# A change to a kernel

A Trainium2 kernel in Tile. Each change is traced through the code before it is run; then its result is given, and at the end why.

## The inputs

From the reference program:

~~~python
D_MODEL = 1024
BATCH = 1
SEQ = 1024
DEPTH = 1
CHUNK = 64
N_MEM = 256
EPS = 1e-6
ROPE_THETA = 10000.0
NEG = -1e30
A_HEADS = 4
A_DK = 64
A_DV = 2 * A_DK
A_QK_W = A_HEADS * 2 * A_DK
A_WIDTH = A_HEADS * A_DV
Q_BLOCK = 128
B_HEADS = 8
B_DH = 64
B_WIDTH = B_HEADS * B_DH
B_LEFT_CHUNKS = 8
B_MAX_REL = 256
X_HEADS = 4
X_DH = D_MODEL // X_HEADS
D_FF = -(-(8 * D_MODEL) // (3 * 256)) * 256
OFF_QA = 0
OFF_KA = OFF_QA + A_QK_W
OFF_VA = OFF_KA + A_QK_W
OFF_QB = OFF_VA + A_WIDTH
OFF_KB = OFF_QB + B_WIDTH
OFF_VB = OFF_KB + B_WIDTH
OFF_GA = OFF_VB + B_WIDTH
OFF_GB = OFF_GA + D_MODEL
IN_COLS = OFF_GB + D_MODEL
kernel_name = "hybrid_diffattn_chunkband_memxattn_swiglu"
_drawn_inputs = setup_inputs
def setup_inputs(seed: int = 0) -> dict:
    key = jax.random.key(seed)
    ks = jax.random.split(key, 24)
    nrm = lambda k, shape, sc: jax.random.normal(k, shape, jnp.float32) * sc
    gain = lambda k, shape: 1.0 + 0.05 * jax.random.normal(k, shape, jnp.float32)
    L = DEPTH
    return {
        "x": nrm(ks[0], (BATCH, SEQ, D_MODEL), 1.0),
        "mem": nrm(ks[1], (BATCH, N_MEM, D_MODEL), 1.0),
        "norm_mix_g": gain(ks[2], (L, D_MODEL)),
        "w_in": nrm(ks[3], (L, D_MODEL, IN_COLS), D_MODEL ** -0.5),
        "lam_q1": nrm(ks[4], (L, A_DK), 0.1),
        "lam_k1": nrm(ks[5], (L, A_DK), 0.1),
        "lam_q2": nrm(ks[6], (L, A_DK), 0.1),
        "lam_k2": nrm(ks[7], (L, A_DK), 0.1),
        "subln_g": gain(ks[8], (L, A_DV)),
        "rel_bias": nrm(ks[9], (L, B_HEADS, 2 * B_MAX_REL + 1), 0.1),
        "w_up_a": nrm(ks[10], (L, A_WIDTH, D_MODEL), A_WIDTH ** -0.5),
        "w_up_b": nrm(ks[11], (L, B_WIDTH, D_MODEL), B_WIDTH ** -0.5),
        "w_out": nrm(ks[12], (L, D_MODEL, D_MODEL), D_MODEL ** -0.5),
        "norm_cross_g": gain(ks[13], (L, D_MODEL)),
        "norm_mem_g": gain(ks[14], (L, D_MODEL)),
        "w_cq": nrm(ks[15], (L, D_MODEL, D_MODEL), D_MODEL ** -0.5),
        "w_ckv": nrm(ks[16], (L, D_MODEL, 2 * D_MODEL), D_MODEL ** -0.5),
        "w_co": nrm(ks[17], (L, D_MODEL, D_MODEL), D_MODEL ** -0.5),
        "norm_ffn_g": gain(ks[18], (L, D_MODEL)),
        "w_gate_up": nrm(ks[19], (L, D_MODEL, 2 * D_FF), D_MODEL ** -0.5),
        "w_down": nrm(ks[20], (L, D_FF, D_MODEL), D_FF ** -0.5),
        "norm_final_g": gain(ks[21], (D_MODEL,)),
    }
def setup_inputs(seed=0):
    import zlib
    import numpy as np
    out = dict(_drawn_inputs(seed))
    spreads = {}
    factors = {'lam_k1': 4.019,
     'lam_q2': 4.261,
     'rel_bias': 8.0,
     'norm_cross_g': 8.0,
     'norm_mem_g': 7.287,
     'norm_ffn_g': 8.0}
    for name, (base, spread) in spreads.items():
        noise = np.random.default_rng([zlib.crc32(name.encode()), seed]).standard_normal(out[name].shape)
        drawn = base * np.exp(spread * noise) if base else spread * noise
        out[name] = __import__('jax').numpy.asarray(drawn.astype(out[name].dtype))
    for name, factor in factors.items():
        out[name] = (out[name] * factor).astype(out[name].dtype)
    return out
~~~

## The kernel

This version passes the check below. Parts that the changes do not touch are left out, as marked.

~~~python
from contextlib import ExitStack
import numpy as np
import concourse.bass as bass
import concourse.tile as tile
from concourse import mybir
from concourse.masks import make_identity
F32 = mybir.dt.float32
F32R = mybir.dt.float32r
BF16 = mybir.dt.bfloat16
AF = mybir.ActivationFunctionType
ALU = mybir.AluOpType
AX = mybir.AxisListType
P = 128
S = 1024
D = 1024
NT = S // P
KT = D // P
HALF = 512
NMEM = 256
DFF = 2816
FT = DFF // P
# ... lines 22 to 28 stand in the diff
BW = (0.5, 0.9, 1.3, 1.3)
def build(tc, x, mem, wqk, wv, wg, wup, wout, wcq, wck, wcv, wco, wgu, wdn,
          bias, lamv, subln_g, g_mix, g_cross, g_mem, g_ffn, g_final, rope, out):
    nc = tc.nc
    pe, act, dve, pool, sp = nc.tensor, nc.scalar, nc.vector, nc.gpsimd, nc.sync
# ... lines 34 to 45 stand in the diff
    pool.memset(mhalf, -0.5)
    def acc_tile():
        return psum.tile([P, HALF], F32, name="acc", tag="acc", bufs=2)
    def big_tile():
        return psum.tile([P, 2, HALF], F32, name="s", tag="s", bufs=2)
    def tr_tile():
        return psum.tile([P, HALF], F32, name="tr", tag="tr", bufs=1)
    def av_tile():
        return psum.tile([P, HALF], F32, name="av", tag="av", bufs=1)
    def t1_tile(shape):
        return t1p.tile(shape, F32R, name="t1", tag="t1")
    def split(hi, lo, src, hi_eng, lo_eng):
        if hi_eng is act:
            act.copy(out=hi, in_=src)
        elif hi_eng is dve:
            dve.tensor_copy(out=hi, in_=src)
# ... lines 62 to 72 stand in the diff
        n = len(terms)
        for i, (lh, ll, rh, rl) in enumerate(terms):
            pe.matmul(acc, lh, rh, start=(i == 0), stop=False)
            pe.matmul(acc, ll, rh, start=False, stop=False)
            pe.matmul(acc, lh, rl, start=False, stop=(i == n - 1))
    def rstd_of(ss, n):
        ms = sm.tile([P, 1], F32, name="ms")
        pool.tensor_scalar(out=ms, in0=ss, scalar1=1.0 / n, scalar2=EPS, op0=ALU.mult, op1=ALU.add)
        r = sm.tile([P, 1], F32, name="rstd")
        pool.tensor_tensor(out=r, in0=ms, in1=mhalf, op=ALU.pow)
        return r
    def rms(xt, gbc, dst):
        ss = sm.tile([P, 1], F32, name="ss")
        act.activation(dst, xt, AF.Square, accum_out=ss)
        r = rstd_of(ss, D)
        dve.scalar_tensor_tensor(out=dst, in0=xt, scalar=r, in1=gbc, op0=ALU.mult, op1=ALU.mult)
    def norm_T(xt, gbc, xn, dst_of):
        rms(xt, gbc, xn)
        to_T(xn, dst_of)
    def to_T(xn, dst_of):
        for g in range(2):
            ps = (tr_tile if g == 0 else av_tile)()
# ... lines 95 to 109 stand in the diff
            h, o = divmod(tt, 4)
            return [self.t[k // 4, h, s][:, k % 4, o * P:(o + 1) * P] for s in range(2)]
    def proj_T(acc, w, src, h):
        prod(acc, [(w[:, 0, k * P:(k + 1) * P], w[:, 1, k * P:(k + 1) * P], *src.mov(k, h)) for k in range(KT)])
# ... lines 114 to 120 stand in the diff
            self.ahead = []
        def add(self, *jobs):
            self.q.extend(jobs)
        def first(self, *jobs):
            i = 1 if self.q and self.q[0].gen is not None else 0
            self.q[i:i] = jobs
        def step(self):
            j = self.q[0]
            if j.gen is None:
# ... lines 130 to 135 left out
            except StopIteration:
                j.done = True
                self.q.pop(0)
# ... lines 139 to 142 left out
        def need(self, *jobs):
            for j in jobs:
                while not j.done:
                    self.step()
        def drain(self):
            while self.q:
                self.step()
    class Job:
        def __init__(self, ws, fn):
            self.ws, self.fn, self.gen, self.done = ws, fn, None, False
# ... lines 153 to 156 left out
    class Units:
        def __init__(self, *srcs, hi_eng=act):
            self.srcs, self.t, self.hi_eng = srcs, None, hi_eng
# ... lines 160 to 171 left out
    feed = Feed()
    stage = []
    hT = HT(t1_tile)
    with tc.tile_pool(name="at", bufs=1, reuse_waits="tile") as at:
        stage[:] = [lambda: at.tile([P, HALF], F32, name="gst", tag="gst", bufs=2)]
        def v_jobs(g, nh, dv):
            ws = Units(wv[2 * g], wv[2 * g + 1], hi_eng=pool if g == 0 else act)
            vt = []
            def run(tt):
                def go(w):
                    if tt % 2 == 0:
                        vt.append(at.tile([P, 2, HALF], F32R, name="v", tag="v", bufs=4))
# ... lines 184 to 187 left out
                    dst = vt[tt // 2][:, tt % 2].rearrange("p (h s d) -> p s h d", s=2, d=dv)
# ... lines 189 to 199 left out
        class QK:
            def __init__(self, iq, ik, is_a):
                self.k = None
                self.q = {}
                uk, uq = Units(wqk[ik]), Units(wqk[iq])
                self.jobs = [Job(u, self.go(wh, h, is_a)) for h in range(2) for wh, u in (("k", uk), ("q", uq))]
            def go(self, which, h, is_a):
                def run(w):
                    acc = acc_tile()
                    yield from projT_steps(acc, w[0], hT, h)
                    hs = slice(h * HALF, (h + 1) * HALF)
# ... lines 211 to 219 left out
                    if is_a:
                        z = at.tile([P, HALF], F32, name="r1", tag="r1", bufs=2)
                        act.activation(z, acc, AF.Copy, scale=sc)
                        for b in range(4):
                            src, dst = b * 32, (b ^ 1) * 32
# ... lines 225 to 239 left out
            def scores(self, s, c, b, k0, nk):
# ... lines 241 to 244 left out
                for j in range(nb):
                    ks = self.k[:, c, k0 + j * w:k0 + (j + 1) * w]
# ... lines 247 to 249 left out
        class UnitA:
            def __init__(self, h, b, qk, v, vj):
                self.h, self.b, self.qk, self.v = h, b, qk, v
                self.pre_s = qk.jobs[:2] if b < 4 else qk.jobs
                self.pre_t = vj[:b + 1]
                self.weight = W0 + W1 * (b + 1) / 8
# ... lines 256 to 258 left out
                p = self.p = at.tile([P, 2, S], F32, name="pp", tag="pa", bufs=2)
# ... lines 260 to 275 left out
            def tr(self, k0):
# ... lines 277 to 281 left out
                pt = self.pt = at.tile([P, 2, HALF], F32R, name="pt", tag="pt", bufs=2)
# ... lines 283 to 314 left out
        class UnitB:
            def __init__(self, pair, c, j, qk, v, vj):
                self.pair, self.c, self.j, self.qk, self.v = pair, c, j, qk, v
                self.pre_s = qk.jobs[:2] if j < 2 else qk.jobs
                self.pre_t = vj[:2 * j + 2]
                self.weight = BW[j]
            def s(self):
# ... lines 322 to 329 left out
                pp = at.tile([P, 2, 640], F32, name="pb", tag="pa", bufs=2)
# ... lines 331 to 348 left out
            def tr(self, kt):
                j, ps = self.j, self.ps
                tr = tr_tile()
                pt = at.tile([P, 2, HALF], F32R, name="pt", tag="pt", bufs=2)
# ... lines 353 to 360 left out
                lo, hi = cells[0] * P, (cells[-1] + 1) * P
# ... lines 362 to 403 left out
        gbc = at.tile([P, D], F32, name="gbc", tag="yt", bufs=1)
        for tt in range(NT):
# ... lines 406 to 416 left out
        sp.dma_start(out=lv.rearrange("p a b -> p (a b)"), in_=lamv.partition_broadcast(P))
# ... lines 418 to 426 left out
        sp.dma_start(out=g08, in_=subln_g.partition_broadcast(P))
        pool.tensor_scalar(out=g08, in0=g08, scalar1=1.0 - LAM_INIT, scalar2=0.0, op0=ALU.mult, op1=ALU.add)
        cs = at.tile([P, 2, S], F32, name="cs", tag="cs", bufs=1)
        sp.dma_start(out=cs, in_=rope.rearrange("a p t -> p a t"))
# ... lines 431 to 437 left out
        def flush():
            nonlocal pend
            if pend:
                un, g, pt = pend
# ... lines 442 to 449 left out
        for n, (hi, u) in enumerate(flat):
            if u is heads[hi][0] and hi < 7:
                feed.first(*qks[hi + 1].jobs)
            if n + 1 < len(flat):
                nx = flat[n + 1][1]
                feed.need(*nx.pre_s)
                nx.s()
            if u is heads[hi][0] and hi % 2 == 0 and hi > 0:
                flush()
                feed.first(*vjs[hi // 2][0])
            gs = u.groups()
            for i, g in enumerate(gs):
                us = (FA if hi < 4 else FB) * u.weight / len(gs)
                step += 1
                feed.fill(us)
                ends(2)
                pt = u.tr(g)
                flush()
                if i == 0:
                    feed.need(*u.pre_t)
                pend = (u, g, pt)
# ... lines 471 to 525 stand in the diff
                for h in range(2):
                    hs = slice(h * HALF, (h + 1) * HALF)
                    prod(pp[:, h], [(w[:, 0, k * P:(k + 1) * P], w[:, 1, k * P:(k + 1) * P], ys[k][:, 0, hs], ys[k][:, 1, hs])
                                    for k in range(4 * i, 4 * i + 4)])
                dve.tensor_tensor(out=sg[i], in0=pp.rearrange("p a b -> p (a b)"), in1=sg[i], op=ALU.mult)
# ... lines 531 to 542 stand in the diff
            cnt[0] += 1
            return alt[cnt[0] % len(alt)]()
        def out_steps(sta, ws, n, cc, tt):
            acc = out_acc()
            yield from prod_steps(acc, [(*sta(k, tt), ws[k // 2][:, 0, (k % 2) * HALF:(k % 2 + 1) * HALF],
                                         ws[k // 2][:, 1, (k % 2) * HALF:(k % 2 + 1) * HALF]) for k in range(n)], 0.65)
            xr = xrow(tt)[:, cc * HALF:(cc + 1) * HALF]
            dve.tensor_tensor(out=xr, in0=xr, in1=acc, op=ALU.add)
        def add_out(*a):
            for _ in out_steps(*a):
                pass
# ... lines 554 to 570 stand in the diff
                split(kT[0][:, c], kT[1][:, c], acc[:, :NMEM], act, dve)
            return Job(Units(wck[c]), go)
        vps = {}
        def cv_job(cc, kg):
            def go(w):
# ... lines 576 to 582 stand in the diff
                    for i in range(2):
                        k = kg * 2 + i
                        lh, ll = (mT[s][:, k, mt * P:(mt + 1) * P] for s in range(2))
                        rh, rl = (w[:, s, i * HALF:(i + 1) * HALF] for s in range(2))
                        pe.matmul(pp[:, mt], lh, rh, start=(k == 0), stop=False)
                        pe.matmul(pp[:, mt], ll, rh, start=False, stop=False)
                        pe.matmul(pp[:, mt], lh, rl, start=False, stop=(k == KT - 1))
# ... lines 590 to 597 stand in the diff
                ws = [unit(wout[cc * 4 + kh * 2 + i]) for i in range(2)]
                if kh == 1 and cc == 0:
# ... lines 600 to 606 stand in the diff
                    add_out(lambda k, t: [mg[kh * 4 + k][:, s, t * P:(t + 1) * P] for s in range(2)], ws, 4, cc, tt)
                    if kh == 1 and cc == 1:
                        xn[tt] = row_tile()
                        rms(xrow(tt), gbc, xn[tt])
                        feed.fill(2.6)
                        if tt:
                            to_T(xn[tt - 1], h2.dst(tt - 1))
        feed.add(*(cv_job(cc, kg) for cc in range(2) for kg in range(4)))
        feed.fill(5)
        to_T(xn[NT - 1], h2.dst(NT - 1))
        feed.drain()
        qs, os_ = {}, {}
# ... lines 619 to 625 stand in the diff
                act.activation(q[:, 0, dt], acc, AF.Copy, scale=0.0625)
                dve.scalar_tensor_tensor(out=q[:, 1, dt], in0=acc, scalar=0.0625, in1=q[:, 0, dt].bitcast(F32),
                                         op0=ALU.mult, op1=ALU.subtract)
            return Job(Units(wcq[h * 2 + dt]), go)
        def o_sta(h):
            return lambda k, t: [os_[h + k // 2, t // 4][:, s, k % 2, (t % 4) * P:(t % 4 + 1) * P] for s in range(2)]
        def co_job(h, cc):
            def go(w):
                for tt in range(NT):
                    yield from out_steps(o_sta(h), w, 2, cc, tt)
            return Job(Units(wco[h * 2 + cc]), go)
        class UnitX:
            def __init__(self, h, hh):
                self.h, self.hh = h, hh
            def s(self):
                h, q = self.h, qs[self.h, self.hh]
                s = big_tile()
                sq = s.rearrange("p a (b m) -> p (a b) m", m=NMEM)
                for i in range(4):
                    ts = slice(i * P, (i + 1) * P)
# ... lines 646 to 652 stand in the diff
                rs = sm.tile([P, 4], F32, name="rs4")
                dve.reciprocal(rs, sums)
                for i in range(4):
# ... lines 656 to 668 stand in the diff
                for dt in range(2):
                    av = av_tile()
                    c0 = h * 256 + dt * P
                    prod(av, [(vm[0][:, kt, c0:c0 + P], vm[1][:, kt, c0:c0 + P], pts[kt][:, 0], pts[kt][:, 1]) for kt in range(2)])
                    split(o[:, 0, dt], o[:, 1, dt], av, act, dve)
                    feed.fill(1.3)
        alt[:] = [acc_tile]
        Q = {(h, hh): [q_job(h, hh, dt) for dt in range(2)] for h in range(4) for hh in range(2)}
        W = {h: [co_job(h, cc) for cc in range(2)] for h in range(2)}
        feed.add(*Q[0, 0])
        feed.drain()
        todo = []
        hq = {}
        def norms(n):
            while len(todo) > n:
                t, xn = todo.pop(0)
                half, o = divmod(t, 4)
                for g in range(2):
                    ps = (tr_tile if g == 0 else av_tile)()
# ... lines 688 to 699 stand in the diff
                    yield from out_steps(o_sta(2), w, 4, cc, tt)
                    if cc == 1:
# ... lines 702 to 708 stand in the diff
            return Job(Units(wco[4 + cc], wco[6 + cc]), go)
        for h in range(4):
            u0, u1 = UnitX(h, 0), UnitX(h, 1)
            u0.s()
            if 0 < h < 3:
                feed.add(*W[h - 1])
            feed.add(*Q[h, 1])
            feed.fill(26 if 0 < h < 3 else 6)
            if 0 < h < 3:
                feed.need(*W[h - 1])
            u0.t()
            feed.need(*Q[h, 1])
            u1.s()
            if h < 3:
                feed.add(*Q[h + 1, 0])
                feed.fill(6)
            else:
                feed.add(last_job(0, 0))
                feed.fill(8)
            u1.t()
            feed.drain()
# ... lines 730 to 736 stand in the diff
        norms(0)
        psctx.close()
        ff.run()
    ctx.close()
class FeedForward:
# ... lines 742 to 819 stand in the diff
            first = n in ff.FIRST
            if first:
# ... lines 822 to 835 stand in the diff
                if n in (1, 6, 5):
                    ff.act.copy(out=r, in_=acc)
                else:
                    ff.dve.tensor_tensor(out=r, in0=r, in1=acc, op=ALU.add)
    class Tile2:
# ... lines 841 to 846 stand in the diff
            p.read(n)
            g, u, ff = self.g, self.u, self.ff
            act, dve, pool, sp = ff.act, ff.dve, ff.pool, ff.sp
            if p is g:
                if n == 1:
                    self.down_weights()
                elif n == 7:
                    act.activation(g.r[1][:, 1], g.r[1][:, 1], AF.Silu)
                elif n == 3:
                    act.activation(g.r[0], g.r[0], AF.Silu)
                elif n == 4:
# ... lines 858 to 889 stand in the diff
                q = self.items[min(k, len(self.items) - 1)][1]
# ... lines 891 to 900 stand in the diff
                self.items += t.items(ns)
        self.loaded = []
        self.mov_early()
        for i in range(AHEAD):
            self.make(i)
    def run(self):
        with self.tc.tile_pool(name="fps", bufs=1, space=bass.MemoryType.PSUM, reuse_waits="tile") as self.fps:
            for i, (t, p, n) in enumerate(self.items):
                if i == 1:
                    self.mov_late()
                self.make(i + AHEAD)
                p.mm(n)
# ... lines 913 to 939 stand in the diff
            make(i)
        xs = []
        sf = self.cst.tile([P, NT, 2], F32, name="sf")
        bks = {}
        fin = []
        def finish(row, o):
            for c in range(2):
                self.tc.keep_in_program_order(dve.scalar_tensor_tensor(
                    out=o[:, c], in0=xs[row][:, c], scalar=sf[:, row, 1:2], in1=gbc[:, c], op0=ALU.mult, op1=ALU.mult))
                sp.dma_start(out=self.out[row * P:(row + 1) * P, c * HALF:(c + 1) * HALF], in_=o[:, c])
        for i, (n, j) in enumerate(steps):
# ... lines 951 to 961 stand in the diff
            if first and j == 0:
                bks[b] = [self.bank() for _ in range(4)]
            hi, lo = ops.pop(i)
            for tt in range(4):
                ts = slice(tt * P, (tt + 1) * P)
                self.prod(bks[b][tt], (hi[:, 0, ts], lo[:, 0, ts]), (hi[:, 1], lo[:, 1]), first and j == 0,
                          j == FT // 2 - 1, not first)
            if j < FT // 2 - 1:
                continue
            for tt in range(4):
                half, c = {1: (0, 0), 2: (0, 0), 6: (0, 1), 5: (1, 1), 7: (1, 1), 3: (0, 1), 4: (1, 0)}[n]
# ... lines 973 to 979 stand in the diff
                    pool.tensor_tensor(out=s1, in0=s0, in1=s1, op=ALU.add)
                    pool.tensor_scalar(out=s1, in0=s1, scalar1=1.0 / D, scalar2=EPS, op0=ALU.mult, op1=ALU.add)
                    pool.tensor_tensor(out=s1, in0=s1, in1=self.mhalf, op=ALU.pow)
                    fin.append((row, o))
                    if tt:
                        finish(*fin[-2])
                    if tt == 3:
                        finish(*fin[-1])
def _cols(w, n=128):
    k, c = w.shape
    return np.ascontiguousarray(w.reshape(k // P, P, c // n, n).transpose(2, 1, 0, 3).reshape(c // n, P, -1))
def _rows(w):
    k, c = w.shape
    return np.ascontiguousarray(w.reshape(k // 256, 2, P, c // HALF, HALF).transpose(3, 0, 2, 1, 4).reshape(-1, P, D))
def _rope():
    pw = (10000.0 ** (np.arange(0, 64, 2) / 64)).astype(np.float32)
    inv = np.float32(1.0) / pw
    ang = (np.arange(S, dtype=np.float32)[:, None] * inv[None, :]).astype(np.float64)
    c, s = np.cos(ang).T.astype(np.float32), np.sin(ang).T.astype(np.float32)
    return np.ascontiguousarray(np.stack([np.concatenate([c, c, c, c]), np.concatenate([-s, s, -s, s])]))
def kernel(**inputs):
# ... lines 1001 to 1029 left out
    args = [nc.dram_tensor(k, v.shape, F32, kind="ExternalInput").ap() for k, v in arrays.items()]
    args.append(nc.dram_tensor("out_0_dram", (S, D), F32, kind="ExternalOutput").ap())
# ... lines 1032 to 1035 left out
~~~

## The check

Each version is built for the chip and then run in the instruction-level simulator with its race detector on. The run must end, and the outputs must be finite and agree with the reference within bounds. A version can fail by a data race, a semaphore race, a deadlock, NaN or inf, wrong values, a read of memory that it has not written, or a refusal by the build. The simulator fills memory that was never written with NaN and refuses most reads of bytes that still belong to an earlier tile. Tile gives a tile its slot at its first write; tiles of one tag take their slots in the order in which the code first writes them, while other ready work may be reordered; a deadlock over slots is found when the kernel is built. The race detector takes semaphore waits and drains, with what follows from them, as order. Queue order serves between TensorE's matmuls and transposes, except in the row-tile case below; on another engine it does not order a compute instruction's write after an earlier compute instruction's read, whatever the distance. It also counts as data races, when nothing orders them, two engines on one PSUM bank and 32-partition quadrant, reads included; two matmuls from different row tiles of one tiling mode into one bank and quadrant; and two Pool instructions in which different Q7 cores both read or both write the same 16 partitions, the cores being counted from each operand's start partition. A wait on an engine's compute instruction covers its earlier compute instructions. Most reads of SBUF or PSUM bytes last written under another tensor's name are refused, padding included.

## Change 1, to the kernel above

~~~diff
--- before.py
+++ after.py
@@ -22,7 +22,6 @@
 EPS = 1e-6
 NEG = -1e30
 LAM_INIT = 0.2
-NC = 50
 AHEAD = 4
 LAG = 1
 F0, FA, FB, W0, W1 = 3, 5.5, 3.8, 0.3, 1.2
@@ -34,12 +33,11 @@
     ctx = ExitStack()
     cst = ctx.enter_context(tc.tile_pool(name="cst", bufs=1))
     sm = ctx.enter_context(tc.tile_pool(name="sm", bufs=4))
-    dram = ctx.enter_context(tc.tile_pool(name="dr", bufs=1, space=bass.MemoryType.DRAM))
+    wp = ctx.enter_context(tc.tile_pool(name="wp", bufs=2))
+    t1p = ctx.enter_context(tc.tile_pool(name="t1", bufs=8))
     psctx = ExitStack()
     psum = psctx.enter_context(tc.tile_pool(name="ps", bufs=1, space=bass.MemoryType.PSUM))
-    early = ExitStack()
-    wp = early.enter_context(tc.tile_pool(name="wp", bufs=2))
-    t1p = early.enter_context(tc.tile_pool(name="t1", bufs=8))
+    dram = ctx.enter_context(tc.tile_pool(name="dr", bufs=1, space=bass.MemoryType.DRAM))
     ident = cst.tile([P, P], F32, name="ident")
     make_identity(nc, ident)
     mhalf = cst.tile([P, 1], F32, name="mhalf")
@@ -62,11 +60,10 @@
         else:
             pool.tensor_scalar(out=hi, in0=src, scalar1=1.0, scalar2=0.0, op0=ALU.mult, op1=ALU.add)
         lo_eng.tensor_tensor(out=lo, in0=src, in1=hi.bitcast(F32), op=ALU.subtract)
-    unit_tiles = [lambda: (wp.tile([P, D], F32, name="raw", tag="raw", bufs=2),
-                           wp.tile([P, 2, D], F32R, name="wsp", tag="wsp", bufs=3))]
     def unit(src, hi_eng=act):
-        raw, w = unit_tiles[0]()
+        raw = wp.tile([P, D], F32, name="raw", tag="raw", bufs=2)
         sp.dma_start(out=raw, in_=src)
+        w = wp.tile([P, 2, D], F32R, name="wsp", tag="wsp", bufs=3)
         split(w[:, 0], w[:, 1], raw, hi_eng, dve)
         return w
     def prod(acc, terms):
@@ -95,15 +92,15 @@
             for i in range(4):
                 k = g * 4 + i
                 pe.transpose(out=ps[:, i * P:(i + 1) * P], in_=xn[:, k * P:(k + 1) * P], identity=ident)
+            hi, lo = dst_of(g)
             v = ps.rearrange("p (a b) -> p a b", a=4)
-            for ks, hi, lo in dst_of(g):
-                split(hi, lo, v[:, ks], act, dve)
+            split(hi, lo, v, act, dve)
     class HT:
         def __init__(self, mk):
             self.t = {(g, h, s): mk([P, 4, HALF]) for h in range(2) for g in range(2) for s in range(2)}
         def dst(self, tt):
             h, o = divmod(tt, 4)
-            return lambda g: [(slice(0, 4), *(self.t[g, h, s][:, :, o * P:(o + 1) * P] for s in range(2)))]
+            return lambda g: tuple(self.t[g, h, s][:, :, o * P:(o + 1) * P] for s in range(2))
         def mov(self, k, h):
             return [self.t[k // 4, h, s][:, k % 4, :] for s in range(2)]
         def sta(self, k, tt):
@@ -114,7 +111,7 @@
     ya_d = [dram.tile([P, S], F32, name=f"ya{i}") for i in range(4)]
     yb_d = [dram.tile([P, S], F32, name=f"yb{i}") for i in range(4)]
     sg_d = [dram.tile([P, S], F32, name=f"sg{i}") for i in range(16)]
-    x_d = [dram.tile([P, D], F32, name=f"xd{i}") for i in range(NT)]
+    x_d = [dram.tile([P, 2, D], F32, name=f"xd{i}") for i in range(4)]
     class Feed:
         def __init__(self):
             self.q = []
@@ -471,55 +468,33 @@
         flush()
         feed.fill(2)
         ends(0)
-        feed.drain()
-    early.close()
     with tc.tile_pool(name="late", bufs=1, reuse_waits="tile") as lt:
-        def c_tile(shape, dt=F32, name="c"):
-            return lt.tile(shape, dt, name=name, tag="c", bufs=NC)
-        class Two:
-            def __init__(self, shape, name):
-                self.t = [c_tile(shape, F32R, name) for _ in range(2)]
-            def __getitem__(self, key):
-                return self.t[key[1]][(key[0], *key[2:])]
-        class Rows:
-            def __init__(self, n, shape, name):
-                self.per = shape[1]
-                self.t = [c_tile(shape, F32R, name) for _ in range(n // self.per)]
-            def __getitem__(self, key):
-                p, k, *rest = key
-                if isinstance(k, slice):
-                    i = k.start % self.per
-                    return self.t[k.start // self.per][(p, slice(i, i + k.stop - k.start), *rest)]
-                return self.t[k // self.per][(p, k % self.per, *rest)]
-        class HT2(HT):
-            def __init__(self):
-                self.t = {(g, h, s): Rows(4, [P, 2, HALF], "h2") for h in range(2) for g in range(2) for s in range(2)}
-            def dst(self, tt):
-                h, o = divmod(tt, 4)
-                return lambda g: [(ks, *(self.t[g, h, s][:, ks, o * P:(o + 1) * P] for s in range(2)))
-                                  for ks in (slice(0, 2), slice(2, 4))]
-        unit_tiles[0] = lambda: (c_tile([P, D], name="raw"), Two([P, D], "wsp"))
+        def t2_tile(shape):
+            return lt.tile(shape, F32R, name="t2", tag="t2", bufs=8)
+        stage[:] = [lambda: lt.tile([P, HALF], F32, name="gst", tag="xs", bufs=4)]
         def row_tile(name="xn"):
-            return c_tile([P, D], name=name)
+            return lt.tile([P, D], F32, name=name, tag="xn", bufs=3)
         def gain_tile(g):
             t = row_tile("gbc")
             sp.dma_start(out=t, in_=g.partition_broadcast(P))
             return t
         ys = []
         for src in ya_d + yb_d:
-            y = Two([P, S], "y")
+            y = t2_tile([P, 2, S])
             raw = y[:, 1].bitcast(F32)
             sp.dma_start(out=raw, in_=src)
             split(y[:, 0], y[:, 1], raw, act, dve)
             ys.append(y)
+        feed.drain()
         mg = []
         for c in range(8):
             w = unit(wup[c])
-            sg = [c_tile([P, S], name="sgt") for _ in range(2)]
+            sgt = lt.tile([P, 2, S], F32, name="sgt", tag="xs", bufs=4)
+            sg = [sgt[:, 0], sgt[:, 1]]
             for i in range(2):
                 sp.dma_start(out=sg[i], in_=sg_d[8 * i + c])
                 act.activation(sg[i], sg[i], AF.Sigmoid)
-            m = Two([P, S], "m")
+            m = t1_tile([P, 2, S])
             mg.append(m)
             for i in range(2):
                 pp = big_tile()
@@ -531,12 +506,12 @@
             pool.tensor_tensor(out=sg[0], in0=sg[0], in1=sg[1], op=ALU.add)
             split(m[:, 0], m[:, 1], sg[0], act, dve)
         xs = []
-        for tt in range(NT):
-            t = row_tile("xs")
-            sp.dma_start(out=t, in_=x[tt * P:(tt + 1) * P, :])
+        for i in range(4):
+            t = lt.tile([P, 2, D], F32, name="xs", tag="xs", bufs=4)
+            sp.dma_start(out=t, in_=x[i * 256:(i + 1) * 256, :].rearrange("(a p) d -> p a d", p=P))
             xs.append(t)
         def xrow(tt):
-            return xs[tt]
+            return xs[tt // 2][:, tt % 2]
         alt = [lambda: big_tile()[:, 0]]
         cnt = [0]
         def out_acc():
@@ -554,17 +529,16 @@
         mT, kT, vm = [], [], []
         def mem_norm():
             gm = gain_tile(g_mem)
-            mT.extend(Rows(8, [P, 4, NMEM], "mT") for _ in range(2))
+            mT.extend(t1_tile([P, 8, NMEM]) for _ in range(2))
             for mt in range(2):
                 t = row_tile("memt")
                 sp.dma_start(out=t, in_=mem[mt * P:(mt + 1) * P, :])
-                norm_T(t, gm, row_tile(), lambda g: [
-                    (slice(0, 4), *(mT[s][:, g * 4:(g + 1) * 4, mt * P:(mt + 1) * P] for s in range(2)))])
+                norm_T(t, gm, row_tile(), lambda g: tuple(mT[s][:, g * 4:(g + 1) * 4, mt * P:(mt + 1) * P] for s in range(2)))
         def ck_job(c):
             def go(w):
                 w = w[0]
                 if c == 0:
-                    kT.extend(Rows(8, [P, 4, NMEM], "kT") for _ in range(2))
+                    kT.extend(t1_tile([P, 8, NMEM]) for _ in range(2))
                 acc = acc_tile()
                 yield from prod_steps(acc[:, :NMEM], [(w[:, 0, k * P:(k + 1) * P], w[:, 1, k * P:(k + 1) * P], mT[0][:, k], mT[1][:, k])
                                                       for k in range(KT)], 0.33)
@@ -576,7 +550,7 @@
                 w = w[0]
                 if kg == 0:
                     if cc == 0:
-                        vm.extend(Rows(2, [P, 1, D], "vm") for _ in range(2))
+                        vm.extend(t1_tile([P, 2, D]) for _ in range(2))
                     vps[cc] = big_tile()
                 pp = vps[cc]
                 for mt in range(2):
@@ -590,8 +564,7 @@
                         yield 0.65
                 if kg == 3:
                     hs = slice(cc * HALF, (cc + 1) * HALF)
-                    for mt in range(2):
-                        split(vm[0][:, mt, hs], vm[1][:, mt, hs], pp[:, mt], act, dve)
+                    split(vm[0][:, :, hs], vm[1][:, :, hs], pp, act, dve)
             return Job(Units(wcv[cc * 4 + kg]), go)
         for kh in range(2):
             for cc in range(2):
@@ -600,7 +573,7 @@
                     mem_norm()
                 if kh == 1 and cc == 1:
                     gbc = gain_tile(g_cross)
-                    h2 = HT2()
+                    h2 = HT(t2_tile)
                     feed.add(*(ck_job(c) for c in range(8)))
                 xn = {}
                 for tt in range(NT):
@@ -619,7 +592,7 @@
         def q_job(h, hh, dt):
             def go(w):
                 if dt == 0:
-                    qs[h, hh] = Two([P, 2, HALF], "q")
+                    qs[h, hh] = t1_tile([P, 2, 2, HALF])
                 q = qs[h, hh]
                 acc = acc_tile()
                 yield from projT_steps(acc, w[0], h2, hh)
@@ -646,7 +619,7 @@
                     prod(sq[:, i], [(q[:, 0, dt, ts], q[:, 1, dt, ts], kT[0][:, h * 2 + dt], kT[1][:, h * 2 + dt]) for dt in range(2)])
                 mx = sm.tile([P, 4], F32, name="mx4")
                 dve.tensor_reduce(out=mx, in_=sq, axis=AX.X, op=ALU.max, negate=True)
-                p = self.p = c_tile([P, 4, NMEM], name="pc")
+                p = self.p = lt.tile([P, 4, NMEM], F32, name="pc", tag="xn", bufs=3)
                 sums = sm.tile([P, 4], F32, name="sum4")
                 for i in range(4):
                     act.activation(p[:, i], sq[:, i], AF.Exp, bias=mx[:, i:i + 1], accum_out=sums[:, i:i + 1])
@@ -656,13 +629,13 @@
                     pool.tensor_scalar(out=p[:, i], in0=p[:, i], scalar1=rs[:, i:i + 1], scalar2=0.0, op0=ALU.mult, op1=ALU.add)
             def t(self):
                 h, p = self.h, self.p
-                o = os_[h, self.hh] = Two([P, 2, HALF], "o")
+                o = os_[h, self.hh] = t1_tile([P, 2, 2, HALF])
                 pts = []
                 for kt in range(2):
                     tr = tr_tile()
                     for i in range(4):
                         pe.transpose(out=tr[:, i * P:(i + 1) * P], in_=p[:, i, kt * P:(kt + 1) * P], identity=ident)
-                    pt = c_tile([P, 2, HALF], F32R, "ptc")
+                    pt = lt.tile([P, 2, HALF], F32R, name="ptc", tag="xn", bufs=3)
                     split(pt[:, 0], pt[:, 1], tr, act, dve)
                     pts.append(pt)
                     feed.fill(1.3)
@@ -688,12 +661,10 @@
                     for i in range(4):
                         k = g * 4 + i
                         pe.transpose(out=ps[:, i * P:(i + 1) * P], in_=xn[:, k * P:(k + 1) * P], identity=ident)
-                    for i in range(2):
-                        if o == 0:
-                            hq[g * 4 + i * 2, half] = c_tile([P, 2, HALF], name="hq")
-                        (act.copy if i == 0 else dve.tensor_copy)(
-                            out=hq[g * 4 + i * 2, half][:, :, o * P:(o + 1) * P],
-                            in_=ps[:, i * 256:(i + 1) * 256].rearrange("p (a b) -> p a b", a=2))
+                    if o == 0:
+                        hq[g, half] = lt.tile([P, 4, HALF], F32, name="hq", tag="t2", bufs=8)
+                    (act.copy if g == 0 else dve.tensor_copy)(
+                        out=hq[g, half][:, :, o * P:(o + 1) * P], in_=ps.rearrange("p (a b) -> p a b", a=4))
         def last_job(hh, cc):
             def go(w):
                 for tt in range(hh * 4, hh * 4 + 4):
@@ -702,7 +673,8 @@
                         norms(1)
                         xn = row_tile()
                         rms(xrow(tt), gbc, xn)
-                        sp.dma_start(out=x_d[tt], in_=xrow(tt))
+                        if tt % 2:
+                            sp.dma_start(out=x_d[tt // 2], in_=xs[tt // 2])
                         todo.append((tt, xn))
                     else:
                         norms(0)
@@ -730,7 +702,16 @@
         gbc = gain_tile(g_ffn)
         feed.add(last_job(0, 1), last_job(1, 0))
         feed.drain()
-        ff = FeedForward(tc, c_tile, cst, sm, dram, hq, x_d, wgu, wdn, g_final, mhalf, out)
+        tiles = {
+            "hidden": lambda name, n: t1p.tile([P, 2, 2, HALF], F32R, name=name, tag="t1") if n in (5, 6, 7, 3) else
+            lt.tile([P, 2, 2, HALF], F32R, name=name, tag="t2", bufs=8),
+            "combo": lambda name: wp.tile([P, 2, 2, HALF], F32R, name=name, tag="wsp", bufs=3),
+            "pair": lambda name: lt.tile([P, 2, D], F32, name=name, tag="xs", bufs=4),
+            "four": lambda name: lt.tile([P, 4, HALF], F32, name=name, tag="t2", bufs=8),
+            "row": lambda name: lt.tile([P, 2, HALF], F32, name=name, tag="xn", bufs=3),
+            "sum": lambda name: wp.tile([P, 2, HALF], F32, name=name, tag="raw", bufs=2),
+        }
+        ff = FeedForward(tc, tiles, cst, dram, hq, x_d, wgu, wdn, g_final, mhalf, out)
         ff.before()
         feed.add(last_job(1, 1))
         feed.drain()
@@ -742,78 +723,74 @@
     ORDER = (1, 2, 6, 5, 7, 3, 4)
     BANK = {1: "a", 6: "a", 7: "a", 4: "a", 2: "d", 5: "c", 3: "c"}
     FIRST = (1, 2, 5)
-    def __init__(self, tc, c_tile, cst, sm, dram, hq, x_d, wgu, wdn, g_final, mhalf, out):
-        self.tc, self.c_tile, self.cst, self.sm = tc, c_tile, cst, sm
+    def __init__(self, tc, tiles, cst, dram, hq, x_d, wgu, wdn, g_final, mhalf, out):
+        self.tc, self.tiles, self.cst = tc, tiles, cst
         self.hq, self.x_d, self.wgu, self.wdn = hq, x_d, wgu, wdn
         self.g_final, self.mhalf, self.out = g_final, mhalf, out
         nc = tc.nc
         self.pe, self.act, self.dve, self.pool, self.sp = nc.tensor, nc.scalar, nc.vector, nc.gpsimd, nc.sync
-        self.a_d = [[dram.tile([P, 2, HALF], F32, name=f"ad{j}_{i}") for i in range(4)] for j in range(FT // 2)]
-        self.w_d = [[dram.tile([P, 2, HALF], F32, name=f"wd{j}_{i}") for i in range(2)] for j in range(FT // 2)]
+        self.a_d, self.s_d, self.w_d = ([dram.tile([P, 4, HALF], F32, name=f"{n}{j}") for j in range(FT // 2)]
+                                        for n in ("ad", "sd", "wd"))
         self.T = {}
-    def raw_tile(self, name="fr"):
-        return self.c_tile([P, 2, HALF], name=name)
-    def split_tile(self, name):
-        return self.c_tile([P, 2, HALF], F32R, name)
     def bank(self):
         return self.fps.tile([P, HALF], F32, name="bk", tag="bk", bufs=8)
-    def split(self, dst, src):
-        self.act.copy(out=dst[:, 0], in_=src)
-        self.dve.tensor_tensor(out=dst[:, 1], in0=src, in1=dst[:, 0].bitcast(F32), op=ALU.subtract)
+    def split(self, hi, lo, src):
+        self.act.copy(out=hi, in_=src)
+        self.dve.tensor_tensor(out=lo, in0=src, in1=hi.bitcast(F32), op=ALU.subtract)
     def prod(self, acc, l, r, start, stop, onto):
         mm = self.pe.matmul
         mm(acc, l[0], r[0], start=start, stop=False, skip_group_check=onto)
         mm(acc, l[1], r[0], start=False, stop=False, skip_group_check=onto)
         mm(acc, l[0], r[1], start=False, stop=stop, skip_group_check=onto)
     def quad(self, k, half):
-        return self.hq[k // 2 * 2, half][:, k % 2]
+        return self.hq[k // 4, half][:, k % 4:k % 4 + 2]
     def put(self, n, i, src):
-        self.T[n, i] = self.split_tile("T")
-        self.split(self.T[n, i], src)
+        t = self.T[n, i] = self.tiles["hidden"]("T", n)
+        self.split(t[:, 0], t[:, 1], src)
     def mov_early(self):
-        for i in range(4):
+        for i in (0, 2):
             self.put(1, i, self.quad(i, 0))
-        for i in range(4):
+        for i in (0, 2):
             self.put(2, i, self.quad(i + 4, 0))
     def mov_late(self):
         dve, pool, sub, quad = self.dve, self.pool, ALU.subtract, self.quad
-        for i in range(4):
+        for i in (0, 2):
             b11, b12, b22 = quad(i, 0), quad(i, 1), quad(i + 4, 1)
             dve.tensor_tensor(out=b11, in0=b12, in1=b11, op=sub)
-            pool.tensor_tensor(out=b12, in0=b22, in1=b12, op=sub)
             self.put(5, i, b11)
             dve.tensor_tensor(out=b11, in0=b22, in1=b11, op=sub)
             self.put(6, i, b11)
-        for i in range(4):
+            pool.tensor_tensor(out=b12, in0=b22, in1=b12, op=sub)
+        for i in (0, 2):
             b21 = quad(i + 4, 0)
             pool.tensor_tensor(out=b21, in0=b21, in1=quad(i, 0), op=sub)
             self.put(7, i, quad(i, 1))
-        for i in range(4):
+        for i in (0, 2):
             self.put(3, i, quad(i + 4, 1))
-        for i in range(4):
+        for i in (0, 2):
             self.put(4, i, quad(i + 4, 0))
     class Pair:
         def __init__(self, ff, f):
             self.ff, self.f = ff, f
         def load(self):
-            self.raw = [self.ff.raw_tile() for _ in range(2)]
+            self.raw = self.ff.tiles["pair"]("fr")
             for i in range(2):
-                self.ff.sp.dma_start(out=self.raw[i], in_=self.ff.wgu[self.f + i].rearrange("p (a b) -> p a b", a=2))
+                self.ff.sp.dma_start(out=self.raw[:, i], in_=self.ff.wgu[self.f + i])
             self.bk = {}
             self.w = {}
-        def make(self, n):
-            (a11, a12), (a21, a22) = ([r[:, 0], r[:, 1]] for r in self.raw)
+        def make(self, n, w, s1):
+            (a11, a12), (a21, a22) = ([self.raw[:, i, :HALF], self.raw[:, i, HALF:]] for i in range(2))
             pool, sub = self.ff.pool, ALU.subtract
             if n == 6:
-                self.s1 = self.ff.raw_tile("s1")[:, 0]
-                pool.tensor_tensor(out=self.s1, in0=a21, in1=a22, op=ALU.add)
+                self.s1 = s1
+                pool.tensor_tensor(out=s1, in0=a21, in1=a22, op=ALU.add)
                 pool.tensor_tensor(out=a21, in0=a11, in1=a21, op=sub)
-                pool.tensor_tensor(out=a11, in0=self.s1, in1=a11, op=sub)
+                pool.tensor_tensor(out=a11, in0=s1, in1=a11, op=sub)
             if n == 3:
                 pool.tensor_tensor(out=a12, in0=a12, in1=a11, op=sub)
             src = {1: a11, 2: a12, 6: a11, 7: a21, 3: a12, 4: a22}[n] if n != 5 else self.s1
-            w = self.w[n] = self.ff.split_tile("w")
-            self.ff.split(w, src)
+            self.w[n] = w
+            self.ff.split(w[:, 0], w[:, 1], src)
         def mm(self, n):
             ff = self.ff
             b = ff.BANK[n]
@@ -822,14 +799,16 @@
                 self.bk[b] = ff.bank()
             w = self.w[n]
             for i in range(4):
-                t = ff.T[n, i]
-                ff.prod(self.bk[b], [w[:, s, i * P:(i + 1) * P] for s in range(2)], [t[:, 0], t[:, 1]],
+                t = ff.T[n, i // 2 * 2]
+                ff.prod(self.bk[b], [w[:, s, i * P:(i + 1) * P] for s in range(2)], [t[:, s, i % 2] for s in range(2)],
                         first and i == 0, i == 3, not first)
         def read(self, n):
             ff = self.ff
             acc = self.bk[ff.BANK[n]]
             if n == 1:
-                self.r = [ff.raw_tile("r") for _ in range(2)]
+                self.r = [ff.tiles["sum" if self.f >= FT else "row"]("r"), None]
+            elif n == 5:
+                self.r[1] = ff.tiles["row"]("r")
             to = {1: (0, 0), 2: (0, 0), 6: (0, 1), 3: (0, 1), 5: (1, 1), 7: (1, 1)}.get(n)
             if to:
                 r = self.r[to[0]][:, to[1]]
@@ -841,6 +820,14 @@
         def __init__(self, ff, f):
             self.ff, self.f = ff, f
             self.g, self.u = ff.Pair(ff, f), ff.Pair(ff, FT + f)
+            self.w = {}
+        def make(self, p, n):
+            o = 0 if p is self.g else 1
+            if o == 0:
+                self.w[n] = self.ff.tiles["combo"]("w")
+                if n == 6:
+                    self.s1 = self.ff.tiles["sum"]("s1")
+            p.make(n, self.w[n][:, o], self.s1[:, o] if n == 6 else None)
         def items(self, ns):
             return [(self, p, n) for n in ns for p in (self.g, self.u)]
         def after(self, p, n):
@@ -858,32 +845,30 @@
                     act.activation(g.r[1][:, 0], g.bk["a"], AF.Silu)
             elif n == 3:
                 pool.tensor_tensor(out=g.r[0], in0=g.r[0], in1=u.r[0], op=ALU.mult)
-                sp.dma_start(out=ff.a_d[self.f // 2][0], in_=g.r[0])
+                sp.dma_start(out=ff.a_d[self.f // 2][:, 0:2], in_=g.r[0])
             elif n == 4:
                 pool.tensor_tensor(out=g.r[1][:, 1], in0=g.r[1][:, 1], in1=u.r[1][:, 1], op=ALU.mult)
                 dve.tensor_tensor(out=g.r[1][:, 0], in0=u.bk["a"], in1=g.r[1][:, 0], op=ALU.mult)
-                sp.dma_start(out=ff.a_d[self.f // 2][1], in_=g.r[1])
-                s12, s34 = ff.raw_tile("s12"), ff.raw_tile("s34")
+                sp.dma_start(out=ff.a_d[self.f // 2][:, 2:4], in_=g.r[1])
+                t = ff.tiles["four"]("s")
                 (a11, a21), (a12, a22) = ([r[:, 0], r[:, 1]] for r in g.r)
-                pool.tensor_tensor(out=s34[:, 0], in0=a11, in1=a21, op=ALU.subtract)
-                dve.tensor_tensor(out=s12[:, 0], in0=a21, in1=a22, op=ALU.add)
-                dve.tensor_tensor(out=s12[:, 1], in0=s12[:, 0], in1=a11, op=ALU.subtract)
-                dve.tensor_tensor(out=s34[:, 1], in0=a12, in1=s12[:, 1], op=ALU.subtract)
-                sp.dma_start(out=ff.a_d[self.f // 2][2], in_=s12)
-                sp.dma_start(out=ff.a_d[self.f // 2][3], in_=s34)
+                pool.tensor_tensor(out=t[:, 2], in0=a11, in1=a21, op=ALU.subtract)
+                dve.tensor_tensor(out=t[:, 0], in0=a21, in1=a22, op=ALU.add)
+                dve.tensor_tensor(out=t[:, 1], in0=t[:, 0], in1=a11, op=ALU.subtract)
+                dve.tensor_tensor(out=t[:, 3], in0=a12, in1=t[:, 1], op=ALU.subtract)
+                sp.dma_start(out=ff.s_d[self.f // 2], in_=t)
         def down_weights(self):
             ff, j = self.ff, self.f // 2
             pool, sp, sub = ff.pool, ff.sp, ALU.subtract
-            w = [ff.raw_tile("dw") for _ in range(2)]
+            w = ff.tiles["four"]("dw")
             for i in range(2):
-                sp.dma_start(out=w[i], in_=ff.wdn[i * (FT // 2) + j].rearrange("p (a b) -> p a b", a=2))
-            (b11, b21), (b12, b22) = ([t[:, 0], t[:, 1]] for t in w)
+                sp.dma_start(out=w[:, 2 * i:2 * i + 2], in_=ff.wdn[i * (FT // 2) + j].rearrange("p (a b) -> p a b", a=2))
+            b11, b21, b12, b22 = (w[:, i] for i in range(4))
             pool.tensor_tensor(out=b11, in0=b12, in1=b11, op=sub)
             pool.tensor_tensor(out=b12, in0=b22, in1=b12, op=sub)
             pool.tensor_tensor(out=b22, in0=b22, in1=b11, op=sub)
             pool.tensor_tensor(out=b21, in0=b21, in1=b22, op=sub)
-            for i in range(2):
-                sp.dma_start(out=ff.w_d[j][i], in_=w[i])
+            sp.dma_start(out=ff.w_d[j], in_=w)
     def make(self, i):
         if i < len(self.items):
             for k in (i, i + 4):
@@ -891,10 +876,10 @@
                 if q not in self.loaded:
                     q.load()
                     self.loaded.append(q)
-            _, p, n = self.items[i]
-            p.make(n)
+            t, p, n = self.items[i]
+            t.make(p, n)
     def before(self):
-        self.tiles = tiles = [self.Tile2(self, f) for f in range(0, FT, 2)]
+        tiles = [self.Tile2(self, f) for f in range(0, FT, 2)]
         self.items = []
         for ns, ts in ((self.ORDER[:2], tiles[:2]), (self.ORDER[2:], tiles[:2]), (self.ORDER, tiles[2:])):
             for t in ts:
@@ -913,27 +898,26 @@
                 t.after(p, n)
             self.down()
     def operands(self, n, j):
-        a, w, n2 = self.a_d[j], self.w_d[j], FT // 2
+        a, s, w, n2 = self.a_d[j], self.s_d[j], self.w_d[j], FT // 2
         lo, hi = slice(0, HALF), slice(HALF, D)
-        return {1: (a[0][:, 0], self.wdn[j][:, lo]), 2: (a[1][:, 0], self.wdn[j][:, hi]),
-                6: (a[2][:, 1], w[1][:, 1]), 5: (a[2][:, 0], w[0][:, 0]), 7: (a[3][:, 0], w[1][:, 0]),
-                3: (a[3][:, 1], self.wdn[n2 + j][:, hi]), 4: (a[1][:, 1], w[0][:, 1])}[n]
+        return {1: (a[:, 0], self.wdn[j][:, lo]), 2: (a[:, 2], self.wdn[j][:, hi]),
+                6: (s[:, 1], w[:, 3]), 5: (s[:, 0], w[:, 0]), 7: (s[:, 2], w[:, 2]),
+                3: (s[:, 3], self.wdn[n2 + j][:, hi]), 4: (a[:, 3], w[:, 1])}[n]
     def down(self):
         act, dve, pool, sp = self.act, self.dve, self.pool, self.sp
         steps = [(n, j) for n in self.ORDER for j in range(FT // 2)]
         raws, ops = {}, {}
         def load(i):
             if i < len(steps):
-                raws[i] = self.raw_tile("dr")
+                raws[i] = self.tiles["four"]("dr")[:, 0:2]
                 for o, src in enumerate(self.operands(*steps[i])):
                     sp.dma_start(out=raws[i][:, o], in_=src)
         def make(i):
             if i < len(steps):
-                hi, lo = self.split_tile("dh"), self.split_tile("dl")
-                act.copy(out=hi, in_=raws[i])
-                dve.tensor_tensor(out=lo, in0=raws[i], in1=hi.bitcast(F32), op=ALU.subtract)
-                ops[i] = hi, lo
-        LOADS, MADE = 8, 3
+                t = self.tiles["combo"]("do")
+                self.split(t[:, 0], t[:, 1], raws[i])
+                ops[i] = t[:, 0], t[:, 1]
+        LOADS, MADE = 8, 2
         for i in range(LOADS):
             load(i)
         for i in range(MADE):
@@ -951,11 +935,11 @@
             load(i + LOADS)
             make(i + MADE)
             if i == 4:
-                for tt in range(NT):
-                    t = self.raw_tile("xr")
-                    sp.dma_start(out=t, in_=self.x_d[tt].rearrange("p (a b) -> p a b", a=2))
-                    xs.append(t)
-                gbc = self.raw_tile("gbc")
+                for x_d in self.x_d:
+                    t = self.tiles["pair"]("xr")
+                    sp.dma_start(out=t, in_=x_d)
+                    xs += [t[:, k].rearrange("p (a b) -> p a b", a=2) for k in range(2)]
+                gbc = self.tiles["row"]("gbc")
                 sp.dma_start(out=gbc, in_=self.g_final.partition_broadcast(P).rearrange("p (a b) -> p a b", a=2))
             b = "a" if self.BANK[n] == "a" else "c"
             first = n in self.FIRST
@@ -973,7 +957,7 @@
                 row = half * 4 + tt
                 dve.tensor_tensor(out=xs[row][:, c], in0=xs[row][:, c], in1=bks[b][tt], op=ALU.add)
                 if n in (3, 4):
-                    o = self.raw_tile("fin")
+                    o = self.tiles["row"]("fin")
                     for cc in range(2):
                         act.activation(o[:, cc], xs[row][:, cc], AF.Square, accum_out=sf[:, row, cc:cc + 1])
                     s0, s1 = sf[:, row, 0:1], sf[:, row, 1:2]
~~~

### Trace

1. The diff, in its order.
 - `NC` goes. Pools `wp` and `t1p` move from `early` to `ctx` and stay open. The DRAM pool opens after `psum`.
 - `unit` always uses tags `raw` (2 slots) and `wsp` (3 slots).
 - `to_T` and `HT.dst` return one pair per group. `x_d` becomes four `[P, 2, D]` tiles.
 - The common tag `c` (50 slots of 4 KiB) becomes `t2` (8 x 8 KiB), `xs` (4 x 8 KiB) and `xn` (3 x 4 KiB). The `m`, `mT`, `kT`, `vm`, `q` and `o` tiles go to `t1` (8 x 8 KiB).
 - `feed.drain()` moves after the `ys` loads, with `stage` on tag `xs`.
 - The `vm` split reads two banks at once. `pc` and `ptc` move to `xn`, `hq` to `t2`.
 - FeedForward gets the dictionary `tiles`: weights on `wsp`, raw pairs on `xs`, hidden operands on `t1`/`t2`, results on `xn`/`raw`. `MADE` goes from 3 to 2, `s_d` is added.

2. Space. `wp` is 2 x 4096 + 3 x 8192 = 32768 bytes, `t1` 65536, `lt` 65536 + 32768 + 12288 = 110592. The sum is 208896 of about 212800 usable, leaving about 3900. Printed `cst` tiles are `ident` 512, `mhalf` and `sf` (64). Six printed `sm` tags at 4 slots of 32 bytes, if so padded, add 768. About 1400 bytes are visible; other `cst`/`sm` tiles are left out. No overflow is shown.

3. Pool lifetimes. Does closing `psctx` before the DRAM pool matter? PSUM was already closed with `lt` open, and the DRAM tiles lie in another memory. Nothing in the printed lines turns on it.

4. `t1` through the merge. `hT` holds 8 slots until `feed.drain()`, which precedes the first `m`. Eight `m` tiles fill the tag. `mem_norm` runs at `kh == 1`, when `mg[0..3]` have had their last read, so `mT` and then `kT` have 4 slots. `vm` comes after the `kh == 1, cc == 1` loop, when `mg[4..7]` are finished. This closes.

5. `t1` in the cross attention. `kT` and `vm` hold 4. At h=3 before `u1.s()`: o(2,0), o(2,1), q(3,1), o(3,0) make 8. q(3,1) is read by `u1.s()` before o(3,1) is written in `u1.t()`. At h=1, `feed.need(*W[h - 1])` frees o(0,0) and o(0,1) before o(1,0). The count never passes 8.

6. `xn`, three slots. In `mem_norm`: gain, `memt`, `xn`. In the cross norm: gain, `xn[tt - 1]`, `xn[tt]`, and `to_T(xn[tt - 1])` precedes the next row. In UnitX: `pc` and two `ptc`, and the next `pc` follows the transposes. In `last_job`, `norms(1)` leaves one row, plus gain and the new one. Three each time.

7. `t2`. Eight `ys` end with `mg`, eight `h2` tiles end with Q[3,1], and `hq` starts only in `last_job(0, 1)`. `hq[0,0]`, `hq[1,0]`, two T1 and two T2 tiles make 6; `hq[0,1]` and `hq[1,1]` make 8. `mov_early` reads half 0, which `norms(0)` in `last_job(1, 0)` has completed. No block here.

8. The `vm` split: `pp` is `[P, 2, HALF]`, `vm[s][:, :, hs]` likewise. The Trainium skill (Advanced Engine Details) says that one instruction may read several PSUM banks. Legal on ACT and DVE.

9. `ff.before()` against tag `xs`. It stands before `feed.add(last_job(1, 1))`. The four `xs` slots hold rows (0,1), (2,3), (4,5), (6,7). Rows 0 to 3 are stored by `last_job(0, 1)`, so `xs[0]` and `xs[1]` are free. Rows 4 to 7 still need `last_job(1, 1)`: `dve.tensor_tensor(out=xr, in0=xr, in1=acc, op=ALU.add)` for cc=1, then `if tt % 2: sp.dma_start(out=x_d[tt // 2], in_=xs[tt // 2])`. `xs[2]` is released after tt=5, `xs[3]` after tt=7.

10. The four calls `make(0..3)`. The items begin t0.g/1, t0.u/1, t0.g/2, t0.u/2, t1.g/1, t1.u/1. With `for k in (i, i + 4)`, `make(0)` loads t0.g and t1.g into the two free `xs` slots. `make(1)` loads t0.u and t1.u, which are the next writes on the tag and must get a slot from `xs[2]`, `xs[3]`, t0.g or t1.g. The raw of t0.g is read up to n=4, and that of t1.g is read for later items. So t0.u waits for `last_job(1, 1)`. Is that only a delay? That depends on what the job itself needs.

11. Tag `wsp` in the same calls. `make(0)` writes `self.w[1]` half 0 from t0.g, slot one. `make(2)` writes `self.w[2]` half 0, slot two. Halves `[:, 1]` belong to `p is self.u` and need the raw of t0.u. Both tiles stay until `p.mm(n)` has run for g and u.

12. `last_job(1, 1)` has `Units(wco[4 + cc], wco[6 + cc])`, sources 5 and 7, each one `unit()` and so one `wsp` tile. It was added after `before()`, so no look-ahead took it earlier. Source 5 gets slot three. Source 7 is the fourth. The job is `out_steps(o_sta(2), w, 4, cc, tt)` with `ws[k // 2]`, k to 3, so already tt=4 needs source 7 and source 5 is held to tt=7.

13. Who can free a slot for source 7?
 - Source 5: only after the job, which needs source 7.
 - t0.w[1]: after the u matmuls of n=1, which need `w[1][:, 1]`, hence the raw of t0.u, hence `xs[2]`, hence the job.
 - t0.w[2]: the same through (u, 2).
 The cycle is wco[7] -> t0.w[1] or t0.w[2] -> t0.u raw -> `xs[2]` -> `last_job(1, 1)` -> wco[7].

14. Could reordering break it? Other ready work may move, but first writes of a tag keep code order: w[1], w[2], source 5, source 7 on `wsp`, and t0.g, t1.g, t0.u on `xs`. The first two of each have inputs ready and nothing later to wait for. In the old form the one tag `c` had 50 slots, so rows and weights did not compete at this point.

15. Rest, briefly. `operands` matches the columns of `s_d` and `w_d`: n=6 takes s 1 and w 3 (b22), n=7 s 2 and w 2, n=5 s 0 and w 0. `quad(i, half)` gives k, k+1 within one `hq` tile for even i. In `mov_late`, b12 is now changed after the reads of b11, and n=5 and n=6 do not use it later. No wrong value appears.

16. Weighed: the space total is unsettled but not shown to overflow. The slot cycle of steps 9 to 14 rests on printed lines and holds on every schedule. The forecast is a deadlock over slots found when the kernel is built.

Verdict before the run: it deadlocks (chance of passing: 12 in 100).

### Result

The version deadlocked.

~~~text
DeadlockException: Deadlock detected!
Tile fr_10529 (needed by I-10530, InstDMACopy from kernel.py::778) is waiting for a slot of tag 'xs' of pool 'late' (bufs=4); all of that tag's slots are held by fr_10520, fr_10523, xs_7671, xs_7673.
Tile wsp_10549 (needed by I-10550, InstTensorCopy from kernel.py::57) is waiting for a slot of tag 'wsp' (without tag= or offset=, a tile's tag is its name) of pool 'wp' (bufs=3); all of that tag's slots are held by w_10526, w_10537, wsp_10544.
Tile acc_10597 (needed by I-10598, InstMatmult from kernel.py::163) is waiting for a slot of tag 'acc' (without tag= or offset=, a tile's tag is its name) of pool 'ps' (bufs=2); all of that tag's slots are held by acc_10552, acc_10574.
If the tiles on a line above must be live at the same time, raise bufs= for their tag or give some of them another tag.
  line 1016, in kernel: with tile.TileContext(nc) as tc:
~~~

## Trying a fix

Steps 9 to 13 found it: fr_10529 is t0.u's raw; xs_7671 and xs_7673 are the late rows. wsp_10549 is wco[7], behind w_10526, w_10537 and source 5, wsp_10544. The job must precede `ff.before()`. Likewise, `xn` faces four live results: g0.r[0], g1.r[0], g0.r[1], u0.r[1].

~~~diff
--- before.py
+++ after.py
@@ -713,7 +713,7 @@
         }
         ff = FeedForward(tc, tiles, cst, dram, hq, x_d, wgu, wdn, g_final, mhalf, out)
-        ff.before()
         feed.add(last_job(1, 1))
         feed.drain()
+        ff.before()
         norms(0)
         psctx.close()
@@ -809,5 +809,5 @@
                 self.r = [ff.tiles["sum" if self.f >= FT else "row"]("r"), None]
             elif n == 5:
-                self.r[1] = ff.tiles["row"]("r")
+                self.r[1] = ff.tiles["four" if self.f >= FT else "row"]("r")
             to = {1: (0, 0), 2: (0, 0), 6: (0, 1), 3: (0, 1), 5: (1, 1), 7: (1, 1)}.get(n)
             if to:
~~~

With `last_job(1, 1)` first, its rows and weights need nothing from FeedForward, and four `xs` slots fit the four raws. Moving u.r[1] to `t2` leaves three `xn` results. Six T tiles leave two `t2` slots, enough for u.r[1] and s; dw is transient. On `raw`, u1.r[0] waits only for s1's n=5 reads, which can run ahead. Pool sizes stay the same. The main risk is another hidden slot cycle in the feed-forward start, or the unsettled space total. Chance of passing: 77 in 100.

The patched version passed the check.

The pass confirms that, with both hunks in, no slot cycle is left and the space total fits; the patched version was not run on a chip. The patch cures the fault and gives up claiming raws and weights ahead of the last job. "The job must precede `ff.before()`" is too strong: by count, making only two items ahead would also leave `wsp` two slots for the job. The `xn` hunk was not tested alone.

## Why change 1 failed

First writes of one tag keep code order, so a prefetch written ahead of a job takes its slots first. It closes a cycle once the job lacks a slot on one tag while the prefetch needs, on another, a slot that only the job frees. Before the change, rows, raws and weights drew on one tag `c` with `NC = 50`.

A second shortage stood behind it, by count and not shown by any message. Tiles that are all live before the first can be released need as many slots. t1's n=1 result is written before t0 finishes, so `xn` faces four with `bufs=3`, and t0's `g.r[0]` is read until n=4, which itself reads `u.r[1]`. Later tiles run whole, one after another, and need only three. The patch gives `u.r[1]` a slot of `t2`.

On a chip. The build stops while the instructions are being ordered, so no program exists and nothing reaches a chip.

The trace in hindsight. The forecast of a deadlock was right, by the real cause. Steps 9 to 13 decided it and hold.

Step 15 did not count the result tiles, where `xn` is one slot short between t0 and t1. That was not run alone, since the patched version mends both places at once.

Step 2 left space open because tiles are left out; the pass, with the same pools and slot counts, settles it. Step 12's remark on look-ahead touches `Feed` lines that are left out.

To carry over. When one large shared tag is divided into small ones, count the slots of each new tag where prefetched tiles are claimed before an older job. Check whether that job still needs a slot on one tag while the prefetch waits for it on another. Count the start of a pipeline apart from its steady state: interleaved first tiles can hold one result more.
